# A change to a kernel

A Trainium2 kernel in raw Bass for eight cores. Each change is traced through the code before it is run; then its result is given, and at the end why.

## The inputs

From the reference program:

~~~python
D_MODEL = 1024
BATCH = 2
SEQ = 8192
DEPTH = 1
MIX_WIDTH = D_MODEL
ATTN_WIDTH = MIX_WIDTH // 2
SSM_WIDTH = MIX_WIDTH - ATTN_WIDTH
HEAD_DIM = 64
N_Q_HEADS = ATTN_WIDTH // HEAD_DIM
N_KV_HEADS = 2
KV_GROUP = N_Q_HEADS // N_KV_HEADS
WINDOW = 128
BLOCK = 128
ROPE_THETA = 500000.0
ROT_DIM = HEAD_DIM // 4
SSM_GROUP_CH = 16
N_SSM_GROUPS = SSM_WIDTH // SSM_GROUP_CH
SSM_STATE = 64
DT_MIN = 0.001
DT_MAX = 0.1
D_FF = 128 * ((8 * D_MODEL // 3 + 127) // 128)
CONV_WIDTH = 3
NORM_EPS = 1e-5
Q_COLS = N_Q_HEADS * HEAD_DIM
KV_COLS = N_KV_HEADS * HEAD_DIM
IN_COLS = Q_COLS + 2 * KV_COLS + SSM_WIDTH
MASK_VALUE = -1e30
def setup_inputs(seed: int = 0) -> dict:
    key = jax.random.key(seed)
    ks = jax.random.split(key, 28)
    f32 = jnp.float32
    nrm = lambda k, shape, s: jax.random.normal(k, shape, f32) * s
    gain = lambda k, shape: 1.0 + 0.01 * jax.random.normal(k, shape, f32)
    L_, G, P, C = DEPTH, N_SSM_GROUPS, SSM_STATE, SSM_GROUP_CH
    x = jax.random.normal(ks[0], (BATCH, SEQ, D_MODEL), f32)
    lam_im = math.pi * jnp.broadcast_to(jnp.arange(P, dtype=f32), (L_, G, P)) + 0.01 * jax.random.normal(ks[6], (L_, G, P), f32)
    log_step = jax.random.uniform(ks[7], (L_, G), f32, math.log(DT_MIN), math.log(DT_MAX))
    return {
        "x": x,
        "ln1_g": gain(ks[1], (L_, D_MODEL)),
        "w_in": nrm(ks[2], (L_, D_MODEL, IN_COLS), D_MODEL ** -0.5),
        "b_in": nrm(ks[3], (L_, IN_COLS), 0.02),
        "sinks": nrm(ks[4], (L_, N_Q_HEADS), 1.0),
        "lam_re": -0.5 + 0.01 * jax.random.normal(ks[5], (L_, G, P), f32),
        "lam_im": lam_im,
        "log_step": log_step,
        "ssm_b_re": nrm(ks[8], (L_, G, P, C), (2 * C) ** -0.5),
        "ssm_b_im": nrm(ks[9], (L_, G, P, C), (2 * C) ** -0.5),
        "ssm_c_re": nrm(ks[10], (L_, G, C, P), (2 * P) ** -0.5),
        "ssm_c_im": nrm(ks[11], (L_, G, C, P), (2 * P) ** -0.5),
        "ssm_d": nrm(ks[12], (L_, G, C), 1.0),
        "w_glu": nrm(ks[13], (L_, SSM_WIDTH, SSM_WIDTH), SSM_WIDTH ** -0.5),
        "b_glu": nrm(ks[14], (L_, SSM_WIDTH), 0.02),
        "g_attn": gain(ks[15], (L_, ATTN_WIDTH)),
        "g_ssm": gain(ks[16], (L_, SSM_WIDTH)),
        "w_out": nrm(ks[17], (L_, MIX_WIDTH, D_MODEL), MIX_WIDTH ** -0.5),
        "ln2_g": gain(ks[18], (L_, D_MODEL)),
        "w_up": nrm(ks[19], (L_, D_MODEL, 2 * D_FF), D_MODEL ** -0.5),
        "conv_w": nrm(ks[20], (L_, CONV_WIDTH, 2 * D_FF), CONV_WIDTH ** -0.5),
        "conv_b": nrm(ks[21], (L_, 2 * D_FF), 0.02),
        "w_down": nrm(ks[22], (L_, D_FF, D_MODEL), D_FF ** -0.5),
        "lnf_g": gain(ks[23], (D_MODEL,)),
    }
~~~

## The kernel

This version passes the check below. Parts that the changes do not touch are left out, as marked.

~~~python
import math
from contextlib import ExitStack
import numpy as np
import ml_dtypes
import concourse.bass as bass
import concourse.mybir as mybir
from concourse.bass_utils import run_bass_kernel_spmd
F32 = mybir.dt.float32
I32 = mybir.dt.int32
BF = mybir.dt.bfloat16
AF = mybir.ActivationFunctionType
ALU = mybir.AluOpType
AX = mybir.AxisListType
D = 1024
SEQ = 8192
QT = 2048
# ... lines 17 to 23 left out
NTOK = QT + 128
# ... lines 25 to 30 left out
    def up(self, name, event, by=1):
        self.n[name] = self.n.get(name, 0) + by
        self.value[name, event] = self.n[name]
        return by
# ... lines 35 to 37 left out
        return 1 if self.known is None else self.known.n[name]
SEMS = """consts memo w_in0 w_in1 w_in2 w_in3 w_in4 w_in5 w_vec w_pool x_in0 x_in1 x_in2 sq ln rstd hn hn_tp hnT u_acc u_out
z_tp z_act z_vec z_edge acc rope_in0 rope_in1 rope_a rope_b rope_add v_out v_tiles
ssm_in prep_v prep_a lb_b lb_a lb_x lb_tp lb pw_keep
# ... lines 42 to 49 stand in the diff
        "prep_v prep_a lb_b lb_a lb_x lb_tp lb pw_keep score mx neg expo esk esk_exp den rden pT pt0 pt1 pv att att_sq "
# ... lines 51 to 59 stand in the diff
NA = 40
WIN = (4, 5, 6, 7, 3, 2, 1, 0)
def build_program(known):
    nc = bass.Bass("TRN2", target_bir_lowering=False)
    cnt = Counts(known)
    def din(name, shape, dt=F32):
        return nc.dram_tensor(name, list(shape), dt, kind="ExternalInput").ap()
    xw = din("xw", [NT, 128, D])
    xo_d = din("xo", [QT, D])
    xh_d = din("xh", [8, D])
# ... lines 70 to 89 left out
    jcol_d = din("jcol", [128, NJ + 1])
    wglu_d = din("wglu", [512, 512])
    bglu_d = din("bglu", [128, 4])
    wout_d = din("wout", [D, D])
    gmix_d = din("gmix", [128, 8])
    g2_d = din("g2", [128, D])
# ... lines 96 to 101 left out
    hs_d = nc.dram_tensor("hs", [QT, D], F32, kind="Internal").ap()
    gs_d = nc.dram_tensor("gs", [512, 8, NJ], F32, kind="Internal").ap()
    es = ExitStack()
    psum = es.enter_context(nc.psum_tensor("psum", [128, 8, 512], F32))
    ps = [psum[:, i, :] for i in range(8)]
    psb = [p.bitcast(BF) for p in ps]
    psumb = psum[:].rearrange("p a b -> p (a b)").bitcast(BF)
    sem = {s: es.enter_context(nc.semaphore(s)) for s in SEMS}
    def at(name, event):
        return sem[name], cnt.of(name, event)
    def end(name):
        return sem[name], cnt.last(name)
    def up(name, event, by=1):
        return sem[name], cnt.up(name, event, by)
    base = (nc.sbuf_base + 31) // 32 * 32
    top = [0]
    def f32(name, n):
        t = nc.alloc_sbuf_tensor_at(name, [128, n], F32, offset=base + 4 * top[0])
        top[0] += (n + 7) // 8 * 8
        return t[:]
    def bf(name, n):
        t = nc.alloc_sbuf_tensor_at(name, [128, n], BF, offset=base + 4 * top[0])
        top[0] += (n // 2 + 7) // 8 * 8
        return t[:]
    ident_b = bf("ident_b", 128)
# ... lines 127 to 137 left out
    bglu = f32("bglu_s", 4)
    gmix = f32("gmix_s", 8)
# ... lines 140 to 142 left out
    halfpi, epst = scalars[:, 0:1], scalars[:, 1:2]
# ... lines 144 to 151 left out
    zq = zp.bitcast(F32).rearrange("p (c w) -> p c w", c=4)
    ybq = zo.rearrange("p (c t n) -> p c t n", c=4, t=8)
    R_Q = top[0]
    qTt = bf("qT", 4 * 17 * 128).rearrange("p (c t) -> p c t", c=4)
    R_K = top[0]
    kTt = bf("kT", 18 * 128)
    Vt = bf("V", 18 * 128).rearrange("p (j n) -> p j n", j=18)
    R_A = top[0]
# ... lines 160 to 165 left out
    R_T = top[0]
# ... lines 167 to 175 left out
    top[0] = R_Q
# ... lines 177 to 179 left out
        top[0] = R_Z + (c * 3 + k) * 1024
# ... lines 181 to 198 left out
    top[0] = R_T
# ... lines 200 to 215 left out
    assert top[0] <= 53215, top[0]
    pwk = (X1[:, 0:G * 9].rearrange("p (g t) -> p g t", g=G), X1[:, 512:512 + G * 9].rearrange("p (g t) -> p g t", g=G))
    top[0] = R_K
    TT = bf("TT", G * 128).rearrange("p (g n) -> p g n", g=G)
    assert top[0] <= R_A
    top[0] = R_A
# ... lines 222 to 224 left out
    CL = bf("CL", G * 144).rearrange("p (g n) -> p g n", g=G)
    assert top[0] <= R_T
    top[0] = R_W
    LY2 = bf("LY2", G * 128).rearrange("p (g n) -> p g n", g=G)
# ... lines 229 to 232 left out
    wv = f32("wv", 2 * NJ).rearrange("p (g j) -> p g j", g=2)
    P1 = [bf(f"P1{i}", 2 * NJ).rearrange("p (g j) -> p g j", g=2) for i in range(2)]
    P2 = [bf(f"P2{i}", 2 * NJ).rearrange("p (g j) -> p g j", g=2) for i in range(2)]
    AB = f32("AB", 16)
    st = f32("st", 8)
    assert top[0] <= 53215, top[0]
    top[0] = R_A + 2 * 2064
    X1c = f32("X1c", 8 * 144).rearrange("p (g t c) -> p g t c", g=8, t=9)
    X2c = f32("X2c", 8 * 144).rearrange("p (g t c) -> p g t c", g=8, t=9)
    assert top[0] <= R_A + 4 * 2064
    top[0] = R_A
# ... lines 244 to 268 stand in the diff
    top[0] = R_H
    wdb = bf("wdb", NFC * D).rearrange("p (f n) -> p f n", f=NFC)
    accg = [f32(f"accg{i}", 410) for i in range(3)]
    accv = [f32(f"accv{i}", 410) for i in range(3)]
    wub = [bf(f"wub{i}", 8 * 256).rearrange("p (c n) -> p c n", c=8) for i in range(2)]
    wds = f32("wds", D)
    wus = f32("wus", 8 * 256).rearrange("p (c n) -> p c n", c=8)
    assert top[0] <= 53215, top[0]
    top[0] = R_A
# ... lines 278 to 280 left out
    osq = bf("osq", D)
    st3 = [f32(f"st3{i}", 2) for i in range(2)]
    assert top[0] <= R_H
    flag2 = flags[:, 2:3]
    cw3 = cw.rearrange("p (c k) -> p c k", k=3)
    wglu_v = wglu_d.rearrange("(c p) n -> p c n", p=128)
# ... lines 287 to 292 stand in the diff
    def jobs(w):
        if w == 5:
            return [("r", 0, 4), ("v", 0, 5), ("r", 0, 0), ("r", 0, 1), ("t", 0, 0), ("r", 0, 2), ("r", 0, 3)]
# ... lines 296 to 300 left out
    def rope_cols(w, h, cj):
        if cj == 5:
            lo, nb, nt = (4 * h, 128, 4) if w > 5 else (0, 32, 8)
            return lambda hn, dc: hn[:, dc, lo:lo + nt, 128 - nb:128], nb * nt, by_place(vT[:, 0:8 * nb])[:, lo:lo + nt, :], nt, nb
        if w == 5 and cj == 4:
            return lambda hn, dc: hn[:, dc, :, 96:128], 256, by_place(kTt[:, 0:256]), 8, 32
        if w == 5:
            return lambda hn, dc: hn[:, dc, :, 112:128], 128, by_place(qTt[:, cj, 0:128]), 8, 16
        n0 = (w - 6) * 8
        dst = qTt[:, cj, (1 + n0) * 128:(9 + n0) * 128] if cj < 4 else kTt[:, (2 + n0) * 128:(10 + n0) * 128]
# ... lines 311 to 313 left out
    def v_tiles(w):
        return slice(0, 2) if w == 5 else slice(2 + (w - 6) * 8, 10 + (w - 6) * 8)
# ... lines 316 to 320 left out
    def order():
        for i in range(NT + 1):
            s, t = divmod(i, 8)
# ... lines 324 to 383 left out
    def lb_factors(n, second):
        gs = slice(n % 4 * 8, n % 4 * 8 + 8)
        return (pw[n // 4][second][:, gs, 7::-1].unsqueeze(3).to_broadcast([128, 8, 8, 16]),
                (bt, bt2)[second][:, gs, :].unsqueeze(2).to_broadcast([128, 8, 8, 16]))
    def cl_factors(c, second):
        gs = slice(c * 8, c * 8 + 8)
# ... lines 390 to 393 left out
    def angles(e, k):
        x, ki = C1[k % 2], S1[k % 2]
        gs = slice(8 * k, 8 * k + 8)
# ... lines 397 to 407 left out
    def pe(e):
# ... lines 409 to 443 left out
        def project(w, kind, h, n):
# ... lines 445 to 455 left out
            cols, num = rope_cols(w, h, n)[0:2]
# ... lines 457 to 532 left out
        def inputs(q):
            if q >= 2 and q % 4 >= 2:
                e.wait_ge(*at("rot_v", (q - 2, 1)))
            for j in range(2):
                ins = e.matmul(ps[q % 2][:, j * 256:(j + 1) * 256], LB[0][:, 2 * q + j, :], Zo[:, 2 * q + j, 0:256], start=True, stop=True)
            ins.then_inc(*up("bu", (q, 0)))
            for j in range(2):
                for r in (0, 64):
                    ins = e.matmul(ps[2 + q % 2][r:r + 64, j * 256:(j + 1) * 256], LB[0][:, 2 * q + j, 64 - r:128 - r], Zo[:, 2 * q + j, 0:256], start=True, stop=True)
            ins.then_inc(*up("bu", (q, 1)))
        def outputs(q):
            e.wait_ge(*at("rot", (q, 1)))
            if q >= 2:
                e.wait_ge(*at("y_out", (q - 2, 1)))
            for j in range(2):
                g = 2 * q + j
                o = ps[4 + (q % 2) * 2 + j][:, 0:NJ]
                e.matmul(o, CL[:, g, 16:144], P1[q % 2][:, j, :], start=True, stop=False)
                e.matmul(o, LY2[:, g, :], P2[q % 2][:, j, :], start=False, stop=False)
                e.matmul(o, TT[:, g, :], Zo[:, g, 0:NJ], start=False, stop=True).then_inc(*up("y_acc", (q, j)))
        for k in range(4):
            for b in range(4):
                if k > 0:
                    e.wait_ge(*at("rot_v", (4 * k - 2 + b % 2, b // 2)))
                for j in range(2):
                    g = 8 * k + 2 * b + j
                    for s in range(3):
                        num = 255 if s == 2 else 256
                        ins = e.matmul(ps[b][:, j * 256:j * 256 + num], LB[2 - s][:, g, :], Zp[:, k, s, 2 * b + j, 0:num],
# ... lines 562 to 564 left out
            e.matmul(ps[0][:, 0:8], swapj, AB[:, 8:16], start=True, stop=True).then_inc(*up("swap", k))
            e.wait_ge(*at("state", k))
            inputs(4 * k)
            for q in range(4 * k, 4 * k + 4):
                if q % 4 < 3:
                    inputs(q + 1)
# ... lines 571 to 621 stand in the diff
            fc, c = divmod(k, 5)
            t0, n = UP[c]
            if c == 0:
                e.wait_ge(*at("wu", fc))
            for gv in range(2):
                if k >= 4:
                    e.wait_ge(*at("tap", (k - 4, gv, 1)))
                for dc in range(8):
                    ins = e.matmul(ps[(2 * k + gv) % 8][:, 0:n + 2], wub[fc % 2][:, dc, gv * 128:(gv + 1) * 128], hn2T[:, dc, t0:t0 + n + 2], start=(dc == 0), stop=(dc == 7))
# ... lines 631 to 633 left out
        for n in range(16):
            for hf in range(2):
                if n >= 2:
                    e.wait_ge(*at("fin", (n - 2, hf)))
                for f in range(NFC):
                    ins = e.matmul(ps[(n % 2) * 2 + hf], actT[:, f, n * 128:(n + 1) * 128], wdb[:, f, hf * 512:(hf + 1) * 512], start=(f == 0), stop=(f == NFC - 1))
                ins.then_inc(*up("down", (n, hf)))
    def act(e):
        e.wait_ge(*end("consts"))
        e.wait_ge(*end("memo"))
        def square(t):
# ... lines 645 to 648 left out
            e.activation(hnb[s], xt[s], AF.Square, scale=1.0 / 32, accum_out=sst[s][:, 0:1]).then_inc(*up("sq", t))
            e.wait_ge(*at("sq", t))
            e.activation(sst[s][:, 1:2], sst[s][:, 0:1], AF.Ln, bias=epst).then_inc(*up("ln", t))
            e.wait_ge(*at("ln", t))
            e.activation(sst[s][:, 1:2], sst[s][:, 1:2], AF.Exp, scale=-0.5).then_inc(*up("rstd", t))
        def turned(t):
# ... lines 655 to 661 left out
            e.activation(hnT[h_buf(s)][:, :, t % 8, :], psb[4 + k % 2].rearrange("p (c t) -> p c t", c=8), AF.Copy).then_inc(*up("hnT", t))
        def expo(n, half):
# ... lines 664 to 666 left out
            for h in range(4 * half, 4 * half + 4):
                e.activation(pbf[n % 2][:, h, :], ps[h // 2][:, h % 2 * 256:h % 2 * 256 + 256], AF.Exp, bias=negm[:, h:h + 1], scale=0.125,
                             accum_out=rsum[n % 2][:, h:h + 1]).then_inc(*up("expo", (n, h)))
        square(0)
        for step, n in PLAN:
# ... lines 672 to 677 left out
            if step == "blocks" and n % 2 == 0:
# ... lines 679 to 683 left out
                e.activation(z_place(n), psb[4 + tp_at["z_act", n] % 2].rearrange("p (g b) -> p g b", g=8), AF.Copy).then_inc(*up("z_act", n))
# ... lines 685 to 687 left out
            if step == "step" and n == "trig":
# ... lines 689 to 691 left out
                e.activation(pr["R"], pr["a"], AF.Exp, scale=2048.0).then_inc(*up("prep_a", "R"))
                for nm, x, ab, s_, c_ in (("p", an9, ki9, pw[0][1], pw[0][0]), ("w", pr["th2"], pr["ab"], pr["fB"], pr["fA"])):
# ... lines 694 to 696 left out
                    e.activation(c_, ab, AF.Sin, bias=halfpi, scale=-1.0).then_inc(*up("prep_a", ("cos", nm)))
            if step == "weight":
                e.wait_ge(*at("lb_tp", n))
                e.activation(LB[n // 4][:, n % 4 * 8:n % 4 * 8 + 8, :], psb[4 + tp_at["lb", n] % 2].rearrange("p (g n) -> p g n", g=8),
                             AF.Copy).then_inc(*up("lb", n))
            if step == "early" and 0 <= n - 2 < 17:
# ... lines 703 to 705 left out
                e.activation(ptb[:, 0:8, :], psb[4 + tp_at["pt0", n - 2] % 2].rearrange("p (j q) -> p j q", j=8), AF.Copy).then_inc(*up("pt0", n - 2))
# ... lines 707 to 710 left out
            if step == "late" and 0 <= n - 3 < 17:
                e.wait_ge(*at("att_sq", n - 3))
                e.activation(arstd, ass, AF.Ln, bias=epst).then_inc(*up("att_ln", n - 3))
                e.wait_ge(*at("att_ln", n - 3))
                e.activation(arstd, arstd, AF.Exp, scale=-0.5).then_inc(*up("att_rstd", n - 3))
            if step == "late" and 0 <= n - 4 < 17:
                e.wait_ge(*at("att_tp", n - 4))
                e.activation(qTt[:, :, (n - 4) * 128:(n - 3) * 128], psb[4 + tp_at["att_mix", n - 4] % 2][:, 0:512].rearrange("p (c t) -> p c t", c=4),
                             AF.Copy).then_inc(*up("att_mix", n - 4))
        for s in PH_A:
            e.wait_ge(*end(s))
        for g4 in range(8):
            e.wait_ge(*at("kt", g4))
            e.activation(Kt[0:16, g4 * 4:(g4 + 1) * 4, :], ps[4 + g4 % 4][0:16, :].rearrange("p (g n) -> p g n", g=4),
                         AF.Copy).then_inc(*up("kt_out", g4))
        for s in PH_P:
            e.wait_ge(*end(s))
        def tables(k):
# ... lines 729 to 731 left out
            e.wait_ge(*at("ang", (k, 3)))
            e.activation(S1[i], C1[i], AF.Sin).then_inc(*up("sin", k))
            e.wait_ge(*at("sin", k))
# ... lines 735 to 740 stand in the diff
                tables(k + 1)
            for q in range(4 * k, 4 * k + 4):
# ... lines 743 to 783 stand in the diff
            fc, c = divmod(k, 5)
            n = UP[c][1]
            for gv, acc in enumerate((accg, accv)):
# ... lines 787 to 790 left out
                e.activation(acc[k % 3][:, 0:n], ps[(2 * k + gv) % 8][:, 2:n + 2], AF.Identity, bias=cb[:, ch:ch + 1], scale=cw3[:, ch, 2:3]).then_inc(*up("evac", (k, gv)))
# ... lines 792 to 802 left out
        for n in range(16):
# ... lines 804 to 807 left out
            e.activation(osq, ob[s], AF.Square, scale=1.0 / 32, accum_out=st3[s][:, 0:1]).then_inc(*up("fin_sq", n))
            e.wait_ge(*at("fin_sq", n))
            e.activation(st3[s][:, 1:2], st3[s][:, 0:1], AF.Sqrt, bias=epst).then_inc(*up("fin_std", n))
    def dve(e):
        e.memset(halfpi, 0.5 * PI).then_inc(*up("memo", "halfpi"))
        e.memset(epst, EPS).then_inc(*up("memo", "epst"))
        e.wait_ge(*end("consts"))
        e.tensor_scalar(nsink, sinkb, -1.0, None, ALU.mult).then_inc(*up("memo", "nsink"))
        def weight(ch, s):
            e.wait_ge(*at(f"w_in{s}", ch))
            e.tensor_tensor(win_part(ch), wst[s].rearrange("p (c n) -> p c n", c=8),
                            g1.unsqueeze(2).to_broadcast([128, 8, 128]), ALU.mult).then_inc(*up("w_vec", ch))
# ... lines 820 to 823 left out
        def u_out(t):
# ... lines 825 to 828 left out
            e.scalar_tensor_tensor(ub[s % 2][:, :, t % 8, :], bub.rearrange("p (g c) -> p g c", g=G), flags[:, WIN[s] // 2:WIN[s] // 2 + 1],
                                   ps[u_bank(t)].rearrange("p (g c) -> p g c", g=G), ALU.mult, ALU.add).then_inc(*up("u_out", t))
        def rope(w, h, cj):
# ... lines 832 to 841 left out
            for s, ps_b, dst, bias, tab in (("rope_a", b, tA, ball[:, cj:cj + 1], c_), ("rope_b", b + 1, tB, ball[:, 5 + cj:6 + cj], s_)):
# ... lines 843 to 846 left out
                e.scalar_tensor_tensor(o, x, bias, tab, ALU.add, ALU.mult).then_inc(*up(s, (w, h, cj)))
        def value(w, kind, h):
            if kind == "v":
# ... lines 850 to 853 left out
                num, dst, nt, nb = rope_cols(w, h, 5)[1:]
                e.tensor_scalar(dst, ps[b % 4][:, 0:num].rearrange("p (t b) -> p t b", t=nt),
                                ball[:, 10:11], None, ALU.add).then_inc(*up("v_out", (w, h)))
            else:
# ... lines 858 to 860 left out
                e.tensor_copy(Vt[:, v_tiles(w), :], psb[b % 4][:, 0:nn * 128].rearrange("p (n d) -> p n d", n=nn)).then_inc(*up("v_tiles", (w, h)))
        def maxima(n):
# ... lines 863 to 872 left out
            e.tensor_tensor(esk[n % 2], sinkb, negm, ALU.add).then_inc(*up("esk", n))
        def denominators(n):
            e.wait_ge(*at("esk_exp", n))
            e.tensor_tensor(rden[n % 2], rsum[n % 2], esk[n % 2], ALU.add).then_inc(*up("den", n))
# ... lines 877 to 888 left out
        def step(ins, event=None):
# ... lines 890 to 987 left out
        for step_, n in PLAN:
# ... lines 989 to 1012 left out
            if step_ == "edge":
                e.wait_ge(*at("z_act", 4 * WIN.index(5) + 2))
                e.wait_ge(*at("z_vec", 4 * WIN.index(5) + 3))
                e.tensor_copy(Zo[:, :, 0:1].rearrange("p (c g) t -> p c g t", c=4), Zp[:, :, 2, :, 255:256]).then_inc(*up("z_edge", "all"))
# ... lines 1017 to 1046 left out
        def earlier(k):
# ... lines 1048 to 1053 left out
            for gi in range(8):
                e.wait_ge(*at("bu_pre", (k, gi // 2)))
                F = ps[gi // 2][:, gi % 2 * 256:gi % 2 * 256 + 256]
                for i, dd in enumerate((D1, D2)):
# ... lines 1058 to 1060 left out
                    e.scalar_tensor_tensor(junk, F, 1.0, dd[:, gi, ::-1], ALU.mult, ALU.mult,
                                           accum_out=AB[:, 8 * i + gi:8 * i + gi + 1]).then_inc(*up("pre", (k, gi, i)))
            e.wait_ge(*at("swap", k))
            e.tensor_tensor(st, ps[0][:, 0:8], AB[:, 0:8], ALU.add).then_inc(*up("state", k))
            e.wait_ge(*at("state", k))
        def rotate(q):
# ... lines 1067 to 1069 left out
            e.tensor_tensor(tm1[q % 2], ps[q % 2].rearrange("p (g j) -> p g j", g=2), C1[i][:, 2 * j:2 * j + 2, 2:258], ALU.mult).then_inc(*up("rot_v", (q, 0)))
# ... lines 1071 to 1073 left out
            e.tensor_tensor(tm2, ps[2 + q % 2].rearrange("p (g j) -> p g j", g=2), S1[i][:, 2 * j:2 * j + 2, 2:258], ALU.mult).then_inc(*up("rot_v", (q, 1)))
        def scan(q):
            k, j = divmod(q, 4)
            i = k % 2
            if q > 0:
                e.wait_ge(*at("rot", (q - 1, 1)))
            e.tensor_copy(wv[:, :, 0:1], st[:, 2 * j:2 * j + 2].unsqueeze(2)).then_inc(*up("st_copy", q))
            e.wait_ge(*at("sum_pool", q))
            for n in range(2):
                g = 2 * q + n
                e.tensor_tensor_scan(wv[:, n, 1:NJ], rho8[:, g:g + 1].to_broadcast([128, 256]), tm1[q % 2][:, n, :], st[:, 2 * j + n:2 * j + n + 1],
                                     ALU.mult, ALU.add).then_inc(*up("scan", (q, n)))
# ... lines 1086 to 1089 left out
            e.tensor_tensor(P1[q % 2], wv, C1[i][:, 2 * j:2 * j + 2, 1:258], ALU.mult).then_inc(*up("rot", (q, 0)))
            e.tensor_tensor(P2[q % 2], wv, S1[i][:, 2 * j:2 * j + 2, 1:258], ALU.mult).then_inc(*up("rot", (q, 1)))
        def y_out(q):
            for j in range(2):
                g = 2 * q + j
                e.wait_ge(*at("y_acc", (q, j)))
                e.scalar_tensor_tensor(yq(g, 1)[:, 0], Zo[:, g, 0:NJ], dsk[:, g:g + 1], ps[4 + (q % 2) * 2 + j][:, 0:NJ],
                                       ALU.mult, ALU.add).then_inc(*up("y_out", (q, j)))
        for k in range(4):
# ... lines 1099 to 1106 left out
                    y_out(q - 2)
            scan(4 * k + 3)
            y_out(4 * k + 2)
# ... lines 1110 to 1151 stand in the diff
            fc, c = divmod(k, 5)
            n = UP[c][1]
            ch = fc + gv * NFC
            a = (accg, accv)[gv][k % 3][:, 0:n]
            e.wait_ge(*at("evac", (k, gv)))
            for i in range(2):
                e.scalar_tensor_tensor(a, ps[(2 * k + gv) % 8][:, 1 - i:n + 1 - i], cw3[:, ch, 1 - i:2 - i], a, ALU.mult, ALU.add).then_inc(*up("tap", (k, gv, i)))
# ... lines 1159 to 1165 left out
        for n in range(16):
# ... lines 1167 to 1170 left out
            for hf in range(2):
                cols = slice(hf * 512, (hf + 1) * 512)
                e.wait_ge(*at("down", (n, hf)))
                e.tensor_tensor(ob[s][:, cols], ps[s * 2 + hf], hr[s][:, cols], ALU.add).then_inc(*up("fin", (n, hf)))
            e.wait_ge(*at("fin_std", n))
# ... lines 1176 to 1185 stand in the diff
            if ch in (6, 8):
                continue
            e.wait_ge(*at(f"w_in{s}", ch))
            e.tensor_tensor(win_part(ch), wst[s].rearrange("p (c n) -> p c n", c=8),
                            g1.unsqueeze(2).to_broadcast([128, 8, 128]), ALU.mult).then_inc(*up("w_pool", ch))
        for step, n in PLAN:
            if step == "job" and n[1] == "r":
                w, kind, h, cj = n
                num, dst, nt, nb = rope_cols(w, h, cj)[1:]
# ... lines 1195 to 1197 left out
                e.tensor_tensor(dst, a, b, ALU.add).then_inc(*up("rope_add", (w, h, cj)))
# ... lines 1199 to 1209 left out
        e.memset(TT, 0.0).then_inc(*up("t_zero", "all"))
# ... lines 1211 to 1217 left out
        for k in range(4):
            for q in range(4 * k, 4 * k + 4):
                e.wait_ge(*at("rot_v", (q, 1)))
                e.tensor_tensor(tm1[q % 2], tm1[q % 2], tm2, ALU.add).then_inc(*up("sum_pool", q))
            if k > 0:
                widen(e, k - 1)
# ... lines 1224 to 1235 stand in the diff
            e.wait_ge(*at("wu_in", fc))
            if fc >= 2:
                e.wait_ge(*at("up", (5 * fc - 6, 1)))
# ... lines 1239 to 1244 left out
        for k in range(5 * NFC):
            fc, c = divmod(k, 5)
            t0, n = UP[c]
# ... lines 1248 to 1253 left out
            e.tensor_tensor(actT[:, fc, t0:t0 + n], accg[k % 3][:, 0:n], accv[k % 3][:, 0:n], ALU.mult).then_inc(*up("act_out", k))
    def widen(e, k):
        e.wait_ge(*at("y_in", k))
        e.tensor_copy(ybq[:, k, :, 0:NJ], zq[:, k, 0:8 * NJ].rearrange("p (t n) -> p t n", t=8)).then_inc(*up("y_bf", k))
    def sp(e):
        for dst, src in CONSTS[0:4]:
            e.dma_start(out=dst, in_=src).then_inc(*up("consts", "all", 16))
# ... lines 1261 to 1275 left out
        for dst, src in CONSTS[4:]:
            e.dma_start(out=dst, in_=src).then_inc(*up("consts", "all", 16))
        for t in range(3, NT):
            if 5 <= t < 16:
                wload(t - 1)
            if t == 9:
                for dst, src in SSM_IN:
                    e.dma_start(out=dst, in_=src).then_inc(*up("ssm_in", "all", 16))
# ... lines 1284 to 1288 left out
        for dst, src in ((cs1, cs1_d), (cs2, cs2_d)):
            e.dma_start(out=dst.rearrange("p g c -> p (g c)"), in_=src).then_inc(*up("cl_in", "all", 16))
        e.wait_ge(*at("cl", 3))
        for r in (0, 64):
            e.dma_start(out=LY2[r:r + 64], in_=CL[64 - r:128 - r, :, 16:144]).then_inc(*up("ly2", "all", 16))
        e.wait_ge(*end("kt_out"))
        e.wait_ge(*end("t_zero"))
        for s in range(8):
# ... lines 1297 to 1332 stand in the diff
            if fc:
                e.wait_ge(*at("wu", fc - 1))
            e.dma_start(out=wus.rearrange("p c n -> p (c n)"), in_=wup_d[fc]).then_inc(*up("wu_in", fc, 16))
# ... lines 1336 to 1340 left out
        e.dma_start(out=lnf, in_=lnf_d).then_inc(*up("lnf_in", "all", 16))
        for n in range(16):
            if n >= 2:
                e.wait_ge(*at("fin", (n - 2, 1)))
            e.dma_start(out=hr[n % 2], in_=hs_d[n * 128:(n + 1) * 128, :]).then_inc(*up(f"hr_in{n % 2}", n, 16))
# ... lines 1346 to 1370 left out
def _host_inputs(inp):
# ... lines 1372 to 1377 left out
    cols = []
# ... lines 1379 to 1391 left out
    cols = np.array(cols)
# ... lines 1393 to 1473 left out
def kernel(**inputs):
# ... lines 1475 to 1478 left out
    res = run_bass_kernel_spmd(nc, maps, core_ids=list(range(8)))
# ... lines 1480 to 1484 left out
~~~

## The check

Each version is built for the chip and then run in the instruction-level simulator with its race detector on. The run must end, and the outputs must be finite and agree with the reference within bounds. A version can fail by a data race, a semaphore race, a deadlock, NaN or inf, wrong values, a read of memory that it has not written, or a refusal by the build. The simulator fills memory that was never written with NaN and refuses most reads of bytes that still belong to an earlier tile.

## Change 1, to the kernel above

~~~diff
--- before.py
+++ after.py
@@ -42,8 +42,8 @@
 score mx neg expo esk esk_exp den rden pT pt0 pt1 pv att att_sq att_ln att_rstd att_hn att_tp att_mix
 cl_in cl_b cl_a cl ly2 kt kt_out t_zero t_put
 ang sin absv cos decay_arg decay coef bu_pre pre swap state st_copy bu rot_v sum_pool scan rot y_acc y_out gelu g_out y_in y_bf
-wg_in g2_in w_glu w_out glu gate gated gsq gss gms gstd grs mix_s mix_h xr_in0 xr_in1 proj res res_sq res_std
-res_rstd res_hn res_tp hn2T hs_out0 hs_out1
+wg_in0 wg_in1 g2_in w_glu w_out glu gate gated gsq gss gms gcol gstd grs mix_s xr_in0 xr_in1 xr_in2 xr_in3 proj res res_sq
+res_std res_rstd res_hn res_tp hn2T hs_out0 hs_out1 hs_out2 hs_out3
 wu_in wu up evac tap silu act_out wd_in wd
 lnf_in hr_in0 hr_in1 down fin fin_sq fin_std fin_rstd fin_out out_w0 out_w1""".split()
 PH_A = ("w_vec w_pool sq ln rstd hn hn_tp hnT u_acc u_out z_tp z_act z_vec z_edge acc rope_a rope_b rope_add v_out v_tiles "
@@ -51,9 +51,9 @@
         "att_ln att_rstd att_hn att_tp att_mix").split()
 PH_P = "cl_b cl_a cl ly2 kt kt_out t_zero t_put".split()
 PH_C = ("ang sin absv cos decay_arg decay coef bu_pre pre swap state st_copy bu rot_v sum_pool scan rot y_acc y_out gelu "
-        "g_out y_in y_bf").split()
-PH_D = ("w_glu w_out glu gate gated gsq gss gms gstd grs mix_s mix_h proj res res_sq res_std "
-        "res_rstd res_hn res_tp hn2T hs_out0 hs_out1").split()
+        "g_out y_in y_bf w_glu w_out").split()
+PH_D = ("glu gate gated gsq gss gms gcol gstd grs mix_s proj res res_sq res_std "
+        "res_rstd res_hn res_tp hn2T hs_out0 hs_out1 hs_out2 hs_out3").split()
 PH_E = "wu up evac tap silu act_out wd".split()
 NT = 64
 NJ = 257
@@ -244,25 +244,28 @@
     hn2T = bf("hn2T", 8 * (QT + 2)).rearrange("p (c t) -> p c t", c=8)
     R_H = top[0]
     top[0] = R_A
-    gsg = f32("gsg", 8 * 4 * NJ).rearrange("p (t c n) -> p t c n", t=8, c=4)
-    mixS = bf("mixS", 4 * QT).rearrange("p (c t) -> p c t", c=4)
-    mixH = bf("mixH", 32).rearrange("p (c t) -> p c t", c=4)
+    wstD = [f32(f"wstD{i}", 2048) for i in range(2)]
+    top[0] = R_A + 4 * 2064
     woutb = bf("woutb", 8 * D).rearrange("p (c n) -> p c n", c=8)
+    mixS = bf("mixS", 4 * 8 * NJ).rearrange("p (c t) -> p c t", c=4)
+    assert top[0] <= R_T + 2048
+    top[0] = R_T + 2048
     wglub = bf("wglub", 4 * 512).rearrange("p (c n) -> p c n", c=4)
+    sq2 = [f32("sq20", 416)]
+    top[0] = R_T + 4096
     g2 = f32("g2_s", D)
-    onesm = f32("onesm", 128)
-    R_D = top[0]
-    wstD = f32("wstD", 8 * 256).rearrange("p (c n) -> p c n", c=8)
-    R_G = top[0]
-    grs = f32("grs", 8 * NJ).rearrange("p (t n) -> p t n", t=8)
-    gx2 = [f32(f"gx2{i}", 4 * NJ).rearrange("p (c n) -> p c n", c=4) for i in range(2)]
+    sq2.append(f32("sq21", 416))
+    top[0] = R_K
+    srow = f32("srow", 8 * NJ)
+    scol = f32("scol", 17)
+    ones = f32("ones", 1)
     st2 = [f32(f"st2{i}", 2) for i in range(2)]
+    assert top[0] <= R_A
+    top[0] = R_T + 6144
+    gs = [f32(f"gs{i}", 416) for i in range(3)]
+    xr = [f32(f"xr{i}", 1024) for i in range(4)]
+    hb2 = [bf(f"hb{i}", 1024) for i in range(2)]
     assert top[0] <= 53215, top[0]
-    top[0] = R_D
-    xt2 = [f32(f"xr{i}", 1024) for i in range(2)]
-    top[0] = R_G
-    ht2 = [f32(f"ht{i}", 1024) for i in range(2)]
-    hb2 = [bf(f"hb{i}", 1024) for i in range(2)]
     top[0] = R_Z
     actT = bf("actT", NFC * QT).rearrange("p (f t) -> p f t", f=NFC)
     assert top[0] <= R_A
@@ -287,6 +290,9 @@
     wout_v = wout_d.rearrange("(c p) n -> p c n", p=128)
     wd_v = wdown_d.rearrange("(f p) n -> p f n", p=128)
     UP = [(0, 410), (410, 410), (820, 410), (1230, 410), (1640, 408)]
+    GC = [(0, 52), (52, 52), (104, 51), (155, 51), (206, 51)]
+    def own_tile(n):
+        return (0, 8) if n == 0 else (8 + 128 * (n - 1), 128)
     def bc16(t):
         return t.unsqueeze(2).to_broadcast([128, G, 16])
     WCH = [(ch, i % 6) for i, ch in enumerate((6, 7, 8, 9, 4, 14, 0, 10, 1, 11, 2, 12, 3, 13, 5))]
@@ -571,51 +577,55 @@
                 outputs(q)
         for s in PH_C:
             e.wait_ge(*end(s))
-        e.wait_ge(*end("w_glu"))
-        def glu(t):
-            for m in range(4):
-                k = t * 4 + m
-                if k >= 6:
-                    e.wait_ge(*at("gate", k - 6))
-                for kc in range(4):
-                    ins = e.matmul(ps[k % 6][:, 0:NJ], wglub[:, kc, m * 128:(m + 1) * 128], ybq[:, kc, t, 0:NJ],
-                                   start=(kc == 0), stop=(kc == 3))
-                ins.then_inc(*up("glu", k))
-        glu(0)
-        for t in range(8):
-            if t + 1 < 8:
-                glu(t + 1)
-            e.wait_ge(*at("gsq", t))
-            if t >= 2:
-                e.wait_ge(*at("gms", t - 2))
+        def glu(k):
+            c, m = divmod(k, 4)
+            j0, nb = GC[c]
+            if k >= 3:
+                e.wait_ge(*at("gate", k - 3))
             for kc in range(4):
-                ins = e.matmul(ps[6 + t % 2][:, 0:NJ], onesm, gx2[t % 2][:, kc, :], start=(kc == 0), stop=(kc == 3))
-            ins.then_inc(*up("gss", t))
-        e.wait_ge(*end("w_out"))
-        e.wait_ge(*end("mix_s"))
-        e.wait_ge(*end("mix_h"))
+                ins = e.matmul(ps[(0, 1, 3)[k % 3]][:, 0:8 * nb], wglub[:, kc, m * 128:(m + 1) * 128],
+                               ybq[:, kc, :, 0:NJ].rearrange("p t j -> p j t")[:, j0:j0 + nb, :], start=(kc == 0), stop=(kc == 3))
+            ins.then_inc(*up("glu", k))
+        def square_sum(k):
+            c, m = divmod(k, 4)
+            e.wait_ge(*at("gsq", k))
+            if m == 0 and c > 0:
+                e.wait_ge(*at("gms", c - 1))
+            e.matmul(ps[2][0:1, 0:8 * GC[c][1]], ones, sq2[k % 2][:, 0:8 * GC[c][1]], start=(m == 0), stop=(m == 3)).then_inc(*up("gss", k))
+        e.wait_ge(*at("gated", "ones"))
+        for k in range(22):
+            if k < 20:
+                glu(k)
+            if k >= 2:
+                square_sum(k - 2)
         def oproj(n):
+            t0, r = own_tile(n)
             for hf in range(2):
                 if n > 0:
                     e.wait_ge(*at("res", (n - 1, hf)))
                 for f in range(8):
-                    if n == 0:
-                        ins = e.matmul(ps[4 + hf][0:8, :], qTt[:, f, 120:128] if f < 4 else mixH[:, f - 4, :], woutb[:, f, hf * 512:(hf + 1) * 512], start=(f == 0), stop=(f == 7))
-                    else:
-                        m = qTt[:, f, n * 128:(n + 1) * 128] if f < 4 else mixS[:, f - 4, (n - 1) * 128:n * 128]
-                        ins = e.matmul(ps[4 + hf], m, woutb[:, f, hf * 512:(hf + 1) * 512], start=(f == 0), stop=(f == 7))
+                    m = qTt[:, f, t0 + 120:t0 + 120 + r] if f < 4 else mixS[:, f - 4, t0:t0 + r]
+                    if n == 0 and f == 4 and hf == 0:
+                        e.wait_ge(*end("mix_s"))
+                    ins = e.matmul(ps[4 + 2 * hf + f // 4][0:r, :], m, woutb[:, f, hf * 512:(hf + 1) * 512], start=(f % 4 == 0), stop=(f % 4 == 3))
                 ins.then_inc(*up("proj", (n, hf)))
-        oproj(0)
+        def turn_rows(n):
+            r = own_tile(n)[1]
+            e.wait_ge(*at("res_hn", n))
+            if n >= 1:
+                e.wait_ge(*at("hn2T", n - 1))
+            for c in range(8):
+                ins = e.transpose(psb[3][:, c * r:(c + 1) * r], hb2[n % 2][0:r, c * 128:(c + 1) * 128], ident_b[0:r, 0:r])
+            ins.then_inc(*up("res_tp", n))
+        e.wait_ge(*at("gms", 4))
         for n in range(17):
-            if n + 1 < 17:
-                oproj(n + 1)
-            r = 8 if n == 0 else 128
-            e.wait_ge(*at("res_hn", n))
+            t0, r = own_tile(n)
+            e.matmul(ps[2][0:r, 420 + n:421 + n], srow[0:1, t0:t0 + r], ones[0:1], start=True, stop=True).then_inc(*up("gcol", n))
+        for n in range(19):
+            if n < 17:
+                oproj(n)
             if n >= 2:
-                e.wait_ge(*at("hn2T", n - 2))
-            for c in range(8):
-                ins = e.transpose(psb[6 + n % 2][:, c * r:(c + 1) * r], hb2[n % 2][0:r, c * 128:(c + 1) * 128], ident_b[0:r, 0:r])
-            ins.then_inc(*up("res_tp", n))
+                turn_rows(n - 2)
         for s in PH_D:
             e.wait_ge(*end(s))
         for k in range(5 * NFC):
@@ -735,6 +745,13 @@
             e.activation(C1[i], C1[i], AF.Abs).then_inc(*up("absv", k))
             e.wait_ge(*at("absv", k))
             e.activation(C1[i], C1[i], AF.Sin, bias=halfpi, scale=-1.0).then_inc(*up("cos", k))
+        def gate_weights(i):
+            e.wait_ge(*at(f"wg_in{i % 2}", i))
+            if i == 0:
+                e.activation(wglub, wstD[0].rearrange("p (c n) -> p c n", c=4), AF.Copy).then_inc(*up("w_glu", "all"))
+                return
+            for c in range(8):
+                e.activation(woutb[:, c, (i - 1) * 256:i * 256], wstD[i % 2][:, c * 256:(c + 1) * 256], AF.Copy, scale=gmix[:, c:c + 1]).then_inc(*up("w_out", (i, c)))
         tables(0)
         for k in range(4):
             if k < 3:
@@ -743,41 +760,53 @@
                 e.wait_ge(*at("y_out", (q, 1)))
                 yy = yq(2 * q, 2)
                 e.activation(yy, yy, AF.Gelu_apprx_tanh).then_inc(*up("gelu", q))
+                if q >= 12:
+                    gate_weights(q - 12)
+        gate_weights(4)
         for s in PH_C:
             e.wait_ge(*end(s))
-        def gate(t):
-            for m in range(4):
-                k = t * 4 + m
-                e.wait_ge(*at("glu", k))
-                e.activation(gsg[:, t, m, :], ps[k % 6][:, 0:NJ], AF.Sigmoid, bias=bglu[:, m:m + 1]).then_inc(*up("gate", k))
-        gate(0)
-        for t in range(8):
-            if t + 1 < 8:
-                gate(t + 1)
-            e.wait_ge(*at("gated", t))
-            if t >= 2:
-                e.wait_ge(*at("gss", t - 2))
-            e.activation(gx2[t % 2], gsg[:, t, :, :], AF.Square, scale=512.0 ** -0.5).then_inc(*up("gsq", t))
-        e.wait_ge(*at("gms", 7))
-        e.activation(grs, grs, AF.Sqrt, bias=epst).then_inc(*up("gstd", "all"))
+        def gate(k):
+            c, m = divmod(k, 4)
+            if k >= 3:
+                e.wait_ge(*at("gsq", k - 3))
+                e.wait_ge(*at("mix_s", k - 3))
+            e.wait_ge(*at("glu", k))
+            n = 8 * GC[c][1]
+            e.activation(gs[k % 3][:, 0:n], ps[(0, 1, 3)[k % 3]][:, 0:n], AF.Sigmoid, bias=bglu[:, m:m + 1]).then_inc(*up("gate", k))
+        def gate_square(k):
+            n = 8 * GC[k // 4][1]
+            e.wait_ge(*at("gated", k))
+            if k >= 2:
+                e.wait_ge(*at("gss", k - 2))
+            e.activation(sq2[k % 2][:, 0:n], gs[k % 3][:, 0:n], AF.Square, scale=512.0 ** -0.5).then_inc(*up("gsq", k))
+        for k in range(21):
+            if k < 20:
+                gate(k)
+            if k >= 1:
+                gate_square(k - 1)
+        e.wait_ge(*end("gcol"))
+        e.activation(scol[0:8, 0:1], ps[2][0:8, 420:421], AF.Sqrt, bias=epst[0:8]).then_inc(*up("gstd", 0))
+        e.activation(scol[:, 1:17], ps[2][:, 421:437], AF.Sqrt, bias=epst).then_inc(*up("gstd", 1))
         def root2(n):
-            r = 8 if n == 0 else 128
+            r = own_tile(n)[1]
             e.wait_ge(*at("res", (n, 1)))
             if n >= 2:
                 e.wait_ge(*at("res_tp", n - 2))
-            e.activation(hb2[n % 2][0:r], ht2[n % 2][0:r], AF.Square, scale=1.0 / 32, accum_out=st2[n % 2][0:r, 0:1]).then_inc(*up("res_sq", n))
+            e.activation(hb2[n % 2][0:r], xr[n % 4][0:r], AF.Square, scale=1.0 / 32, accum_out=st2[n % 2][0:r, 0:1]).then_inc(*up("res_sq", n))
             e.wait_ge(*at("res_sq", n))
             e.activation(st2[n % 2][0:r, 1:2], st2[n % 2][0:r, 0:1], AF.Sqrt, bias=epst[0:r]).then_inc(*up("res_std", n))
-        root2(0)
-        for n in range(17):
-            if n + 1 < 17:
-                root2(n + 1)
+        def turned_rows(n):
             e.wait_ge(*at("res_tp", n))
             if n == 0:
-                e.activation(hn2T[:, :, 0:2], psb[6][:, 0:64].rearrange("p (c t) -> p c t", c=8)[:, :, 6:8], AF.Copy, scale=flag2).then_inc(*up("hn2T", n))
+                e.activation(hn2T[:, :, 0:2], psb[3][:, 0:64].rearrange("p (c t) -> p c t", c=8)[:, :, 6:8], AF.Copy, scale=flag2).then_inc(*up("hn2T", n))
             else:
-                e.activation(hn2T[:, :, (n - 1) * 128 + 2:n * 128 + 2], psb[6 + n % 2].rearrange("p (c t) -> p c t", c=8),
+                e.activation(hn2T[:, :, (n - 1) * 128 + 2:n * 128 + 2], psb[3].rearrange("p (c t) -> p c t", c=8),
                              AF.Copy).then_inc(*up("hn2T", n))
+        for n in range(19):
+            if n >= 2:
+                turned_rows(n - 2)
+            if n < 17:
+                root2(n)
         for s in PH_D:
             e.wait_ge(*end(s))
         def evac(k):
@@ -1110,42 +1139,51 @@
             y_out(4 * k + 3)
         for s in PH_C:
             e.wait_ge(*end(s))
-        def mean(t):
-            e.wait_ge(*at("gss", t))
-            e.tensor_copy(grs[:, t, :], ps[6 + t % 2][:, 0:NJ]).then_inc(*up("gms", t))
-        e.memset(onesm, 1.0).then_inc(*up("gated", "ones"))
-        for t in range(8):
-            e.wait_ge(*at("gate", 4 * t + 3))
-            e.tensor_tensor(gsg[:, t, :, :], gsg[:, t, :, :], zq[:, :, t * NJ:(t + 1) * NJ], ALU.mult).then_inc(*up("gated", t))
-            if t > 0:
-                mean(t - 1)
-        mean(7)
-        e.wait_ge(*at("gstd", "all"))
-        for t in range(8):
-            e.reciprocal(grs[:, t, :], grs[:, t, :]).then_inc(*up("grs", t))
-            if t > 0:
-                normed(e, t - 1)
-        normed(e, 7)
-        e.tensor_tensor(mixH, gsg[:, :, :, 0].rearrange("p t c -> p c t"),
-                        grs[:, :, 0].unsqueeze(1).to_broadcast([128, 4, 8]), ALU.mult).then_inc(*up("mix_h", "all"))
+        e.memset(ones, 1.0).then_inc(*up("gated", "ones"))
+        def gated(k):
+            c, m = divmod(k, 4)
+            j0, nb = GC[c]
+            e.wait_ge(*at("gate", k))
+            g = gs[k % 3][:, 0:8 * nb].rearrange("p (j t) -> p j t", t=8)
+            y = zq[:, m, 0:8 * NJ].rearrange("p (t j) -> p j t", t=8)[:, j0:j0 + nb, :]
+            e.tensor_tensor(g, g, y, ALU.mult).then_inc(*up("gated", k))
+        def sums(c):
+            j0, nb = GC[c]
+            e.wait_ge(*at("gss", 4 * c + 3))
+            e.tensor_copy(srow[0:1, 8 * j0:8 * (j0 + nb)], ps[2][0:1, 0:8 * nb]).then_inc(*up("gms", c))
+        for k in range(20):
+            gated(k)
+            if k % 4 == 3 and k > 4:
+                sums(k // 4 - 1)
+        sums(4)
+        e.wait_ge(*at("gstd", 1))
+        e.reciprocal(scol[0:8, 0:1], scol[0:8, 0:1]).then_inc(*up("grs", 0))
+        e.reciprocal(scol[:, 1:17], scol[:, 1:17]).then_inc(*up("grs", 1))
         def resid(n):
+            s = n % 4
+            r = own_tile(n)[1]
+            e.wait_ge(*at(f"xr_in{s}", n))
+            if n == 0:
+                e.wait_ge(*at("grs", 1))
+            for hf in range(2):
+                h = xr[s][0:r, hf * 512:(hf + 1) * 512]
+                e.wait_ge(*at("proj", (n, hf)))
+                e.scalar_tensor_tensor(h, ps[5 + 2 * hf][0:r, :], scol[0:r, n:n + 1], h, ALU.mult, ALU.add).then_inc(*up("res", (n, hf, "ssm")))
+                e.wait_ge(*at("res", (n, hf, "ssm")))
+                e.tensor_tensor(h, ps[4 + 2 * hf][0:r, :], h, ALU.add).then_inc(*up("res", (n, hf)))
+        def norm2(n):
             s = n % 2
-            r = 8 if n == 0 else 128
-            e.wait_ge(*at(f"xr_in{s}", n))
-            if n >= 2:
-                e.wait_ge(*at(f"hs_out{s}", n - 2) if n > 2 else at("res_hn", 0))
-                e.wait_ge(*at("res_tp", n - 2))
-            for hf in range(2):
-                cols = slice(hf * 512, (hf + 1) * 512)
-                e.wait_ge(*at("proj", (n, hf)))
-                e.tensor_tensor(ht2[s][0:r, cols], ps[4 + hf][0:r, :], xt2[s][0:r, cols], ALU.add).then_inc(*up("res", (n, hf)))
+            r = own_tile(n)[1]
             e.wait_ge(*at("res_std", n))
             e.reciprocal(st2[s][0:r, 1:2], st2[s][0:r, 1:2]).then_inc(*up("res_rstd", n))
             e.wait_ge(*at("res_rstd", n))
-            e.scalar_tensor_tensor(hb2[s][0:r], ht2[s][0:r], st2[s][0:r, 1:2], g2[0:r], ALU.mult, ALU.mult).then_inc(*up("res_hn", n))
+            e.scalar_tensor_tensor(hb2[s][0:r], xr[n % 4][0:r], st2[s][0:r, 1:2], g2[0:r], ALU.mult, ALU.mult).then_inc(*up("res_hn", n))
         e.wait_ge(*at("g2_in", "all"))
-        for n in range(17):
-            resid(n)
+        for n in range(18):
+            if n < 17:
+                resid(n)
+            if n >= 1:
+                norm2(n - 1)
         for s in PH_D:
             e.wait_ge(*end(s))
         def taps(k, gv):
@@ -1176,10 +1214,6 @@
             e.reciprocal(st3[s][:, 1:2], st3[s][:, 1:2]).then_inc(*up("fin_rstd", n))
             e.wait_ge(*at("fin_rstd", n))
             e.scalar_tensor_tensor(ob[s], ob[s], st3[s][:, 1:2], lnf, ALU.mult, ALU.mult).then_inc(*up("fin_out", n))
-    def normed(e, t):
-        e.wait_ge(*at("grs", t))
-        e.tensor_tensor(mixS.rearrange("p c (j t) -> p c j t", t=8)[:, :, :, t], gsg[:, t, :, 1:NJ],
-                        grs[:, t, 1:NJ].unsqueeze(1).to_broadcast([128, 4, 256]), ALU.mult).then_inc(*up("mix_s", t))
     def pool(e):
         e.wait_ge(*end("consts"))
         for ch, s in WCH:
@@ -1224,12 +1258,11 @@
         widen(e, 3)
         for s in PH_C:
             e.wait_ge(*end(s))
-        for hf in range(2):
-            e.wait_ge(*at("wg_in", ("g", hf)))
-            e.tensor_copy(wglub[:, :, hf * 256:(hf + 1) * 256], wstD[:, 0:4, :]).then_inc(*up("w_glu", hf))
-        for hf in range(4):
-            e.wait_ge(*at("wg_in", ("o", hf)))
-            e.tensor_tensor(woutb[:, :, hf * 256:(hf + 1) * 256], wstD, gmix.unsqueeze(2).to_broadcast([128, 8, 256]), ALU.mult).then_inc(*up("w_out", hf))
+        for k in range(20):
+            c, m = divmod(k, 4)
+            j0, nb = GC[c]
+            e.wait_ge(*at("gated", k))
+            e.tensor_copy(mixS[:, m, 8 * j0:8 * (j0 + nb)], gs[k % 3][:, 0:8 * nb]).then_inc(*up("mix_s", k))
         for s in PH_D:
             e.wait_ge(*end(s))
         def weight_up(fc):
@@ -1297,36 +1330,45 @@
             e.dma_start(out=TT[s * 16:(s + 1) * 16, :, s * 16:128], in_=Kt[0:16, :, 0:128 - s * 16]).then_inc(*up("t_put", "all", 16))
         for s in PH_P:
             e.wait_ge(*end(s))
+        def gate_weights(i):
+            if i >= 2:
+                e.wait_ge(*(at("w_glu", "all") if i == 2 else at("w_out", (i - 2, 7))))
+            src = wglu_v if i == 0 else wout_v[:, :, (i - 1) * 256:i * 256]
+            e.dma_start(out=wstD[i % 2].rearrange("p (c n) -> p c n", c=4 if i == 0 else 8), in_=src).then_inc(*up(f"wg_in{i % 2}", i, 16))
         for k in range(4):
+            if k == 3:
+                e.wait_ge(*at("rot", (11, 1)))
+                for i in range(2):
+                    gate_weights(i)
+                e.dma_start(out=g2, in_=g2_d).then_inc(*up("g2_in", "all", 16))
+                for i in range(2, 4):
+                    gate_weights(i)
             e.wait_ge(*at("gelu", 4 * k + 3))
             dst = gs_d[128 * k:128 * k + 128].rearrange("(g c) t n -> t c g n", c=16)
             for t in range(8):
                 e.dma_start(out=dst[t], in_=yq(8 * k, 8)[t * 16:(t + 1) * 16]).then_inc(*up("g_out", k, 16))
             e.wait_ge(*at("g_out", k))
             e.dma_start(out=zq[:, k, 0:8 * NJ], in_=gs_d[128 * k:128 * k + 128].rearrange("c t n -> c (t n)")).then_inc(*up("y_in", k, 16))
+        gate_weights(4)
         for s in PH_C:
             e.wait_ge(*end(s))
-        for hf in range(2):
-            if hf:
-                e.wait_ge(*at("w_glu", hf - 1))
-            e.dma_start(out=wstD[:, 0:4, :], in_=wglu_v[:, :, hf * 256:(hf + 1) * 256]).then_inc(*up("wg_in", ("g", hf), 16))
-        e.dma_start(out=g2, in_=g2_d).then_inc(*up("g2_in", "all", 16))
-        for hf in range(4):
-            e.wait_ge(*(at("w_out", hf - 1) if hf else at("w_glu", 1)))
-            e.dma_start(out=wstD, in_=wout_v[:, :, hf * 256:(hf + 1) * 256]).then_inc(*up("wg_in", ("o", hf), 16))
-        e.wait_ge(*end("w_out"))
         def rload(n):
-            if n >= 2:
-                e.wait_ge(*at("res", (n - 2, 1)))
+            if n >= 4:
+                e.wait_ge(*at(f"hs_out{n % 4}", n - 4) if n > 4 else at("res_hn", 0))
+                if n > 4:
+                    e.wait_ge(*at("res_hn", n - 4))
             if n == 0:
-                e.dma_start(out=xt2[0][0:8], in_=xh_d).then_inc(*up("xr_in0", n, 16))
+                e.dma_start(out=xr[0][0:8], in_=xh_d).then_inc(*up("xr_in0", n, 16))
             else:
-                e.dma_start(out=xt2[n % 2], in_=xo_d[(n - 1) * 128:n * 128, :]).then_inc(*up(f"xr_in{n % 2}", n, 16))
+                e.dma_start(out=xr[n % 4], in_=xo_d[(n - 1) * 128:n * 128, :]).then_inc(*up(f"xr_in{n % 4}", n, 16))
+        for n in range(4):
+            rload(n)
         for n in range(17):
-            rload(n)
             if n > 0:
                 e.wait_ge(*at("res", (n, 1)))
-                e.dma_start(out=hs_d[(n - 1) * 128:n * 128, :], in_=ht2[n % 2]).then_inc(*up(f"hs_out{n % 2}", n, 16))
+                e.dma_start(out=hs_d[(n - 1) * 128:n * 128, :], in_=xr[n % 4]).then_inc(*up(f"hs_out{n % 4}", n, 16))
+            if 4 <= n + 3 < 17:
+                rload(n + 3)
         for s in PH_D:
             e.wait_ge(*end(s))
         for fc in range(NFC):
~~~

### Trace

1. The hunks, in order.
 - SEMS: adds wg_in0/1, gcol, xr_in2/3, hs_out2/3; drops wg_in and mix_h.
 - PH lists: w_glu and w_out move into PH_C; PH_D gets gcol and the four hs_out.
 - Layout: wstD, woutb, mixS, wglub, sq2, g2, srow, scol, ones, st2, gs, xr, hb2 are placed anew.
 - GC and own_tile: five column chunks over 257, and 17 row tiles.
 - PE: glu on banks 0, 1, 3; square_sum and gcol on bank 2; oproj on banks 4 to 7; turn_rows on bank 3.
 - ACT: gate_weights in the scan phase; gate, gate_square, scol roots, root2, turned_rows.
 - DVE: gated, sums, reciprocals, resid, norm2.
 - Pool: mixS copies replace the weight casts; `normed`, which DVE called, goes.
 - SP: gate_weights loads, four-slot rload, hs_out stores.

2. Chunks. GC widths 52+52+51+51+51 = 257 = NJ, and 8·52 = 416 columns fit a 512-word bank and the 416-word gs and sq2 buffers. own_tile(0) = (0, 8), own_tile(1) = (8, 128), own_tile(16) = (1928, 128), ending at 2056 = 8·257. For attention, `t0 + 120` gives 120 for n = 0 and 128n after that. The indices agree.

3. Layout. Within the printed sizes: srow 2056 + scol 24 + ones 8 + st2 16 = 2104 words at R_K, and kT plus V hold 2304 words there, so R_A is not passed. hn2T takes 8200 words from R_A, below woutb at R_A+8256, so only wstD lies under it, and wstD is last read before PH_C ends. What the scan phase holds under wstD, woutb, wglub and g2 depends on lines 160-175, 200-215 and 222-232, which are left out. The early loads wait on `at("rot", (11, 1))`; whether that frees every byte under them cannot be settled from the print.

4. Early weights: can SP and ACT block each other? SP issues loads 0 and 1, then load 2 waits on w_glu and load 3 on w_out (1,7). ACT consumes 0 after gelu 12, 1 after gelu 13, 2 after 14, 3 after 15. SP then waits for gelu 15, which needs only loads 0 to 2 consumed, all issued by then. Load 4 waits on w_out (2,7). Each wg_in semaphore has one load in flight. No cycle.

5. Gating, PE against ACT. PE runs `for k in range(22)`: glu(k), then square_sum(k-2). glu(k) waits gate k-3, which matches the three banks (0, 1, 3). ACT runs gate(k), then gate_square(k-1). gate(k) waits gsq k-3 and mix_s k-3, matching gs[k % 3]. gate_square(j) waits gss j-2, matching sq2[j % 2].
 First trips: PE glu(0), glu(1), then glu(2) and square_sum(0). ACT gate(0), gate(1), gate_square(0), which gives gsq 0. These proceed.

6. Bank 2 reuse. The sums of chunk c accumulate in `ps[2][0:1, ...]` with start at m == 0, so square_sum must not restart until DVE has copied the previous chunk: `if m == 0 and c > 0: e.wait_ge(*at("gms", c - 1))`. Who raises gms 0, and when? Only `sums(0)` on DVE. The DVE loop is
 `gated(k)` then `if k % 4 == 3 and k > 4: sums(k // 4 - 1)`.
 At k = 3 the test k > 4 fails. At k = 7 it calls sums(0). So gms 0 comes behind gated(7) in DVE's stream.

7. The middle trip by hand. PE iteration k = 6 issues glu(6), which needs gate 3, then square_sum(4). divmod(4, 4) = (1, 0), so PE waits for gsq 4 and then for gms 0.
 gms 0 needs DVE past gated(7), whose first instruction is `e.wait_ge(*at("gate", k))` with k = 7.
 gate 7 is raised by ACT's gate(7), which has `e.wait_ge(*at("glu", k))`, so glu 7.
 glu 7 is raised by PE iteration k = 7, which stands after square_sum(4) in PE's own stream.
 The cycle is: PE square_sum(4) → gms 0 → DVE gated(7) → gate 7 → ACT → glu 7 → PE iteration 7.

8. Can anything break that cycle? The increments on glu are attached to PE matmuls only, `ins.then_inc(*up("glu", k))`, with one matmul group per k. PE has issued glu(0) to glu(6), so the count stands at 7 and glu 7 needs 8. The gate semaphore is raised only by gate(k); the gms semaphore only by sums. The Trainium skill's PSUM page says MATMULs start and complete in program order, and its TensorE page limits the reordering to pulling LDWEIGHTS ahead. So glu(7) cannot overtake the wait in front of square_sum(4). DVE cannot reach sums(0) either: gated(7) waits first. All these lines are printed in full.

9. Do the engines actually reach that point? PE glu(3) needs gate 0, glu(6) needs gate 3; gate(3) needs gsq 0 and mix_s 0. gsq 0 needs gated 0; mix_s 0 is Pool's copy after gated 0. gate_square(2) waits gss 0, given by PE iteration 2. Everything up to gated(6) runs free of gms, so PE arrives at the wait and stops. If some earlier phase fails, it would only be through the unseen overlaps of step 3.

10. Remaining places, briefly. sums(c) waits gss 4c+3, which PE gives at iteration 4c+5, so the copy itself is well ordered. gcol waits gms 4 and writes columns 420 to 436 as [r, 1] from K = 1 operands on partition 0; srow and ones are written by DVE before. The scol roots wait the end of gcol, the reciprocals wait gstd 1, and resid(0) waits grs 1.

11. Output projection. oproj(n) waits res (n-1, hf) before reusing its two banks. resid reads bank 5+2·hf, then 4+2·hf, and raises res (n, hf) last. rload(n+3) waits for hs_out and res_hn of n-1, which covers the store, the square and norm2 on xr slot (n-1) % 4. turn_rows(n) waits hn2T n-1 for bank 3. ACT at iteration n does turned_rows(n-2) before root2(n), and PE's turn_rows(n-2) needs only norm2(n-2), done after resid(n-1). No cycle there.

12. Weighing. The cycle in steps 6 to 8 is closed by printed lines on three engines and is independent of timing. The possible overlap in step 3 is unproved and rests on lines left out; it could come first only if the unseen layout clashes. The forecast is a hang in the gating loop: PE at square_sum(4), DVE at gated(7), ACT at gate(7).

Verdict before the run: it deadlocks (chance of passing: 2 in 100).

### Result

The version deadlocked.

~~~text
DeadlockException: Deadlock detected!
simulate(): machine quiescent with 5 timeline(s) still parked — deadlock:
  Core 0: PE waits for DVE, DVE waits for ACT, ACT waits for PE.
  Core 0: PE is stuck at I-4010 (EventSemaphore, just before kernel.py:594): gms (Sem203) is 0 and must be >= 1. DVE I-11653 (TensorCopy, kernel.py:1153) would add 1, but comes 3 instructions after I-11650, where DVE is stuck; 4 more instructions would add to it.
  Core 0: DVE is stuck at I-11650 (EventSemaphore, just before kernel.py:1149): gate (Sem199) is 7 and must be >= 8. ACT I-8681 (Activation, kernel.py:775) would add 1, but comes 1 instruction after I-8680, where ACT is stuck; 12 more instructions would add to it.
  Core 0: ACT is stuck at I-8680 (EventSemaphore, just before kernel.py:775): glu (Sem198) is 7 and must be >= 8. PE I-4016 (Matmult, kernel.py:586) would add 1, but comes 6 instructions after I-4010, where PE is stuck; 12 more instructions would add to it.
  Core 0: SP is stuck at I-14284 (EventSemaphore, just before kernel.py:1369): res (Sem213) is 0 and must be >= 8. DVE I-11693 (TensorScalarPtr, kernel.py:1171) would add 1, but comes 43 instructions after I-11650, where DVE is stuck; 67 more instructions would add to it.
  Core 0: PL is stuck at I-13460 (EventSemaphore, just before kernel.py:1265): gated (Sem200) is 8 and must be >= 9. DVE I-11651 (TensorTensor, kernel.py:1149) would add 1, but comes 1 instruction after I-11650, where DVE is stuck; 12 more instructions would add to it.
~~~

## Trying a fix

Steps 6 to 8 found this cycle: PE needs `gms` >= 1, DVE `gate` >= 8, ACT `glu` >= 8. The repair must copy chunk c before `gated(4c+7)`. Calling `sums(c)` after `gated(4c+5)` does so and keeps both PE's order and the bank-2 guard.

~~~diff
--- before.py
+++ after.py
@@ -1154,5 +1154,5 @@
         for k in range(20):
             gated(k)
-            if k % 4 == 3 and k > 4:
+            if k % 4 == 1 and k > 4:
                 sums(k // 4 - 1)
         sums(4)
~~~

sums(0) to sums(3) now follow gated 5, 9, 13 and 17. Each needs gss 4c+3 from PE iteration 4c+5, whose glu needs only gate 4c+2 and whose square needs only gated 4c+3, so the cycle opens. The order of the gms counts is unchanged. The remaining risk is an overlap of the early weight buffers with scan data in left-out layout lines, or a race after the gating loop; a pass is more likely than not. Chance of passing: 77 in 100.

The patched version passed the check.

The run confirms the one-line move, in the simulator and not on a chip. It cures the cycle; gated(4c+6) and gated(4c+7) now stand behind the copy of chunk c in DVE's stream.

"The repair must copy chunk c before `gated(4c+7)`" is too strong: issuing glu(4c+7) before square_sum(4c+4) would also serve. "whose square needs only gated 4c+3" is false: gsq 4c+3 also stands behind gate(4c+4) and gss 4c+1. No further place shows the slip.

## Why change 1 failed

The rule comes from the waits and each engine's program order: a wait must not need, through other engines, an increment later in its own stream. Before the change, PE ran `glu(t + 1)` ahead of its wait for gms t-2, in alternating banks `ps[6 + t % 2]`, and `mean(t - 1)` trailed by one trip. A chip would hang as well (not run): the Trainium skill's page on debugging hangs lists unsatisfiable semaphore waits as a cause.

The trace in hindsight. Steps 6 to 8 decided it. Gate, which the trace did not count, stands where step 7's cycle puts it.

Step 11 is false twice. "needs only norm2(n-2)": turn_rows(n-2) also waits hn2T n-3 from n = 3 on. "rload(n+3) waits for hs_out and res_hn of n-1": at n = 1, rload(4) waits `res_hn` 0 alone, since tile 0 has no store. Neither touches the verdict.

Step 3 rested on left-out layout lines, though it wrongly counts lines 166 and 225 to 228, which are printed, among them. The patched version keeps that layout and those early loads, so its doubt is settled for the simulator, not for a chip.

To carry over. When an accumulator bank is single-buffered and its evacuation is delayed by some loop trips on another engine, write out, for the first reuse, which producer trip the evacuating engine must see first, and check that the waiting engine issues that trip before its wait.
